# A change to a kernel

A Trainium2 kernel in Tile. Each change is traced through the code before it is run; then its result is given, and at the end why.

## The reference

~~~python
import numpy as np
def setup_inputs():
    batch, seq, dim = 32, 512, 1024
    return {
        "x": np.random.randn(batch, seq, dim).astype(np.float32),
        "divisor": float(dim),
    }
def reference(x: np.ndarray, divisor: float) -> np.ndarray:
    return (np.sum(x, axis=-1) / divisor).astype(np.float32)
import numpy as _np_drawn
_drawn = setup_inputs
def setup_inputs():
    _np_drawn.random.seed(247205658)
    return _drawn()
~~~

## The kernel

This version passes the check below.

~~~python
import copy
import dataclasses
from contextlib import ExitStack
import concourse.bass as bass
import concourse.tile as tile
from concourse import bass_utils, mybir
from concourse._compat import with_exitstack
F32 = mybir.dt.float32
ADD = mybir.AluOpType.add
COPY = mybir.ActivationFunctionType.Copy
AX = mybir.AxisListType.X
SP = mybir.EngineType.SP
def start_loads_at_once(nc):
    first, body = nc.main_func.blocks[0], nc.main_func.blocks[1]
    loads = []
    for i in body.instructions:
        if i.engine == SP:
            if type(i).__name__ != "InstDMACopy" or (i.sync_info and i.sync_info.on_wait):
                break
            loads.append(i)
    names = {i.name for i in loads}
    assert names
    body.instructions = [i for i in body.instructions if i.name not in names]
    at = next(
        k for k, i in enumerate(first.instructions) if i.engine == SP and type(i).__name__ == "InstDrain"
    )
    first.instructions = first.instructions[:at] + loads + first.instructions[at:]
def with_sync(i, on_wait=None, on_update=None):
    s = i.sync_info
    return copy.replace(
        i,
        sync_info=mybir.SyncInfo(
            on_wait=s.on_wait if on_wait is None else on_wait,
            on_update=s.on_update if on_update is None else on_update,
        ),
    )
def latest_wait_first(nc):
    def rank(i, w):
        own = {"DVE": "DVE_", "Activation": "Activation_", "SP": "DVE_", "Pool": "DVE_"}
        if w.ant_name.startswith("DMAHW") and i.engine != SP:
            return 0
        return 1 if w.ant_name.startswith(own.get(str(i.engine).split(".")[-1], "?")) else 2
    for block in nc.main_func.blocks[1:2]:
        block.instructions = [
            with_sync(i, on_wait=tuple(sorted(i.sync_info.on_wait, key=lambda w: rank(i, w))))
            if i.sync_info and len(i.sync_info.on_wait) > 1
            else i
            for i in block.instructions
        ]
def close_while_storing(nc, landed):
    body, end = nc.main_func.blocks[1], nc.main_func.blocks[-1]
    store = [i for i in body.instructions if i.engine == SP and type(i).__name__ == "InstDMACopy"][-1]
    (lane,) = store.sync_info.on_update
    drain = end.instructions[0]
    assert drain.engine == SP and type(drain).__name__ == "InstDrain"
    needs = {w.id: w for w in drain.sync_info.on_wait}
    assert needs[lane.id].wait_value > lane.update_value
    needs[lane.id] = dataclasses.replace(
        needs[lane.id], wait_value=needs[lane.id].wait_value - lane.update_value
    )
    (done,) = [w for w in store.sync_info.on_wait if w.ant_name.startswith("DVE_")]
    assert needs[done.id].wait_value == done.wait_value
    del needs[done.id]
    own = dict(sync_type="semaphore", id=landed.num, ant_name=landed.name)
    add = mybir.SyncUpdate(update_mode="sem-add-imm", update_value=16, **own)
    sub = mybir.SyncUpdate(update_mode="sem-sub-imm", update_value=16, **own)
    last = nc.sync.wait_ge(landed, 16).ins
    assert nc.main_func.blocks[-1].instructions[-1].name == last.name
    body.instructions = [i for i in body.instructions if i.name != store.name]
    end.instructions = [
        with_sync(store, on_wait=store.sync_info.on_wait, on_update=(add,)),
        with_sync(drain, on_wait=tuple(needs.values())),
        *end.instructions[1:-1],
        with_sync(last, on_update=(sub,)),
    ]
@with_exitstack
def kernel_body(
    ctx: ExitStack,
    tc: tile.TileContext,
    x: bass.AP,
    divisor: float,
    out: bass.AP,
):
    nc = tc.nc
    landed = nc.alloc_semaphore("landed")
    nc.at_finalize(start_loads_at_once)
    nc.at_finalize(latest_wait_first)
    nc.at_finalize(lambda nc: close_while_storing(nc, landed))
    xf = x.flatten_outer_dims()
    N, D = xf.shape
    P = nc.NUM_PARTITIONS
    scale = 1.0 / float(divisor)
    J = N // P
    assert J * P == N
    F, L = 16, 16
    M = J - F - L
    W = M + L
    x_first = bass.AP(tensor=x.tensor, offset=0, ap=[[F * D, P], [D, F], [1, D]])
    x_main = bass.AP(tensor=x.tensor, offset=P * F * D, ap=[[W * D, P], [D, M], [1, D]])
    x_last = bass.AP(tensor=x.tensor, offset=P * F * D + M * D, ap=[[W * D, P], [D, L], [1, D]])
    o_first = bass.AP(tensor=out.tensor, offset=0, ap=[[F, P], [1, F]])
    o_main = bass.AP(tensor=out.tensor, offset=P * F, ap=[[W, P], [1, M]])
    o_last = bass.AP(tensor=out.tensor, offset=P * F + M, ap=[[W, P], [1, L]])
    first = [(2, 0), (14, 0)]
    main = [(16, 0)] * 4 + [(16, 4), (16, 7)]
    last = [(9, 4), (4, 2), (2, 1)]
    assert sum(n for n, _ in first) == F
    assert sum(n for n, _ in main) == M and sum(n for n, _ in last) == L - 1
    pad = ctx.enter_context(tc.tile_pool(name="pad", bufs=1))
    pad.tile([P, 224], F32, name="pad")
    bulk = ctx.enter_context(tc.tile_pool(name="bulk", bufs=3))
    one = ctx.enter_context(tc.tile_pool(name="one", bufs=1))
    psum = ctx.enter_context(tc.tile_pool(name="junk", bufs=4, space=bass.MemoryType.PSUM))
    c = 512
    t2 = one.tile([P, 2, D], F32, name="t2")
    pa = one.tile([P, c], F32, name="pa")
    pb = one.tile([P, D - c + 16], F32, name="pb")[:, : D - c + 2]
    res0 = one.tile([P, F], F32, name="res0")
    res = one.tile([P, M], F32, name="res")
    fin = one.tile([P, L], F32, name="fin")
    nc.gpsimd.memset(pb[:, D - c :], 0.0)
    def load(dst, src):
        tc.keep_in_program_order(nc.sync.dma_start(out=dst, in_=src))
    def act_sum(dst, src, by=1.0):
        junk = psum.tile([P, D], F32, name="junk")
        nc.scalar.activation(junk, src, COPY, scale=by, accum_out=dst)
    def dve_mean(dst, src, by=scale):
        h = src.shape[-1] // 2
        nc.vector.tensor_tensor_reduce(
            out=src[:, :h], in0=src[:, :h], in1=src[:, h:], scale=by, scalar=0.0,
            op0=ADD, op1=ADD, accum_out=dst,
        )
    for loads, src, dst in ((first, x_first, res0), (main, x_main, res)):
        j = 0
        for rows, on_act in loads:
            t = bulk.tile([P, 16, D], F32, name="t")
            load(t[:, :rows, :], src[:, j : j + rows, :])
            d = rows - on_act
            for i in range(d, rows):
                act_sum(dst[:, j + i : j + i + 1], t[:, i, :])
            nc.vector.reduce_sum(out=dst[:, j : j + d], in_=t[:, :d, :], axis=AX)
            j += rows
        nc.gpsimd.tensor_scalar_mul(out=dst, in0=dst, scalar1=scale)
    j = 0
    for rows, on_act in last:
        t = t2 if rows == 2 else bulk.tile([P, 16, D], F32, name="t")[:, :rows, :]
        load(t, x_last[:, j : j + rows, :])
        d = rows - on_act
        for i in range(rows):
            if i < d:
                dve_mean(fin[:, j + i : j + i + 1], t[:, i, :])
            else:
                act_sum(fin[:, j + i : j + i + 1], t[:, i, :], by=scale)
        j += rows
    load(pa, x_last[:, j, :c])
    load(pb[:, : D - c], x_last[:, j, c:])
    tc.keep_in_program_order(nc.sync.dma_start(out=o_first, in_=res0))
    tc.keep_in_program_order(nc.sync.dma_start(out=o_main, in_=res))
    dve_mean(pb[:, D - c : D - c + 1], pa, by=1.0)
    dve_mean(fin[:, j:], pb)
    tc.keep_in_program_order(nc.sync.dma_start(out=o_last, in_=fin))
_INS = ['x', 'divisor']
_OUTS = [((32, 512), 'float32')]
_NUMBERS = {'divisor': 1024.0}
def kernel(**inputs):
    import numpy as _np
    import concourse.bacc as _bacc
    import concourse.tile as _tile
    from concourse import mybir as _mybir
    from concourse.bass_utils import run_bass_kernel_spmd as _run
    nc = _bacc.Bacc("TRN2", target_bir_lowering=False, num_devices=1)
    arrays, args = {}, []
    for name in _INS:
        if name in _NUMBERS:
            args.append(_NUMBERS[name])
            continue
        a = _np.ascontiguousarray(inputs[name])
        if a.dtype.kind in "iu":
            a = a.astype(_np.int64)
        arrays[f"in_{name}_dram"] = a
        args.append(nc.dram_tensor(f"in_{name}_dram", a.shape, _mybir.dt.from_np(a.dtype), kind="ExternalInput").ap())
    for i, (shape, dtype) in enumerate(_OUTS):
        dt = _mybir.dt.from_np(_np.dtype(dtype))
        args.append(nc.dram_tensor(f"out_{i}_dram", shape, dt, kind="ExternalOutput").ap())
    with _tile.TileContext(nc) as tc:
        kernel_body(tc, *args)
    r = _run(nc, [arrays], core_ids=[0])
    got = tuple(r.results[0][f"out_{i}_dram"] for i in range(len(_OUTS)))
    return got[0]
~~~

## The check

Each version is built for the chip and then run in the instruction-level simulator with its race detector on. The run must end, and the outputs must be finite and agree with the reference within bounds. A version can fail by a data race, a semaphore race, a deadlock, NaN or inf, wrong values, a read of memory that it has not written, or a refusal by the build. The simulator fills memory that was never written with NaN and refuses most reads of bytes that still belong to an earlier tile. Tile gives a tile its slot at its first write; tiles of one tag take their slots in the order in which the code first writes them, while other ready work may be reordered; a deadlock over slots is found when the kernel is built.

## Change 1, to the kernel above

~~~diff
--- before.py
+++ after.py
@@ -10,6 +10,8 @@
 COPY = mybir.ActivationFunctionType.Copy
 AX = mybir.AxisListType.X
 SP = mybir.EngineType.SP
+DVE = mybir.EngineType.DVE
+POOL = mybir.EngineType.Pool
 def start_loads_at_once(nc):
     first, body = nc.main_func.blocks[0], nc.main_func.blocks[1]
     loads = []
@@ -26,7 +28,7 @@
     )
     first.instructions = first.instructions[:at] + loads + first.instructions[at:]
 def with_sync(i, on_wait=None, on_update=None):
-    s = i.sync_info
+    s = i.sync_info or mybir.SyncInfo(on_wait=(), on_update=())
     return copy.replace(
         i,
         sync_info=mybir.SyncInfo(
@@ -49,29 +51,48 @@
         ]
 def close_while_storing(nc, landed):
     body, end = nc.main_func.blocks[1], nc.main_func.blocks[-1]
+    own = dict(sync_type="semaphore", id=landed.num, ant_name=landed.name)
+    def update(mode, value):
+        return (mybir.SyncUpdate(update_mode=mode, update_value=value, **own),)
     store = [i for i in body.instructions if i.engine == SP and type(i).__name__ == "InstDMACopy"][-1]
     (lane,) = store.sync_info.on_update
-    drain = end.instructions[0]
+    (done,) = [w for w in store.sync_info.on_wait if w.ant_name.startswith("DVE_")]
+    others = tuple(w for w in store.sync_info.on_wait if w.id != done.id)
+    result = [i for i in body.instructions if i.engine == DVE and i.sync_info and i.sync_info.on_update][-1]
+    (count,) = result.sync_info.on_update
+    assert (count.id, count.update_mode, count.update_value) == (done.id, "sem-inc", 1)
+    drain, *rest = end.instructions
     assert drain.engine == SP and type(drain).__name__ == "InstDrain"
     needs = {w.id: w for w in drain.sync_info.on_wait}
     assert needs[lane.id].wait_value > lane.update_value
     needs[lane.id] = dataclasses.replace(
         needs[lane.id], wait_value=needs[lane.id].wait_value - lane.update_value
     )
-    (done,) = [w for w in store.sync_info.on_wait if w.ant_name.startswith("DVE_")]
     assert needs[done.id].wait_value == done.wait_value
-    del needs[done.id]
-    own = dict(sync_type="semaphore", id=landed.num, ant_name=landed.name)
-    add = mybir.SyncUpdate(update_mode="sem-add-imm", update_value=16, **own)
-    sub = mybir.SyncUpdate(update_mode="sem-sub-imm", update_value=16, **own)
-    last = nc.sync.wait_ge(landed, 16).ins
+    needs[done.id] = dataclasses.replace(done, wait_value=done.wait_value - 1)
+    def first(engine, among):
+        i = next(i for i in among if i.engine == engine)
+        assert type(i).__name__ == "InstDrain"
+        return i
+    enter, gather = first(SP, rest), first(POOL, rest)
+    last = nc.sync.wait_ge(landed, 17).ins
     assert nc.main_func.blocks[-1].instructions[-1].name == last.name
-    body.instructions = [i for i in body.instructions if i.name != store.name]
+    body.instructions = [
+        with_sync(i, on_update=update("sem-inc", 1)) if i.name == result.name else i
+        for i in body.instructions
+        if i.name != store.name
+    ]
+    issued = dataclasses.replace(done, id=landed.num, ant_name=landed.name, wait_value=1)
     end.instructions = [
-        with_sync(store, on_wait=store.sync_info.on_wait, on_update=(add,)),
-        with_sync(drain, on_wait=tuple(needs.values())),
-        *end.instructions[1:-1],
-        with_sync(last, on_update=(sub,)),
+        with_sync(drain, on_wait=others),
+        enter,
+        with_sync(store, on_wait=(issued,), on_update=update("sem-add-imm", 16)),
+        *(
+            with_sync(i, on_wait=tuple(needs.values())) if i.name == gather.name else i
+            for i in rest
+            if i.name not in (enter.name, last.name)
+        ),
+        with_sync(last, on_update=update("sem-sub-imm", 17)),
     ]
 @with_exitstack
 def kernel_body(
~~~

### Trace

1. The diff, in order.
 - New constants `DVE`, `POOL`: engine types only.
 - `with_sync`: an instruction whose `sync_info` is empty now gets an empty one.
 - `close_while_storing`, head: `update` helper on `landed`; `done`, `others`, `result`, `count` are looked up; `drain, *rest` splits the end block.
 - The `DVE_` wait in `needs` is kept at one less instead of deleted.
 - `enter` and `gather`: the first SP and first Pool instruction of `rest`, both asserted drains.
 - The final wait goes from 16 to 17, the subtraction from 16 to 17.
 - `result` increments `landed` instead of its `DVE_` semaphore; the store waits for `landed` >= 1.
 - The end block becomes drain(others), enter, store, the rest with `needs` on `gather`, last.
 - No tile, slot, bank, shape or index changes.

2. Which instruction is `result`? The last DVE instruction in the body with an update. The DVE chain ends with `dve_mean(pb[:, D - c : D - c + 1], pa, by=1.0)` and then `dve_mean(fin[:, j:], pb)`, j = 9+4+2 = 15. The second reads pb, including the column that the first writes, so it comes after it. The kept check `needs[done.id].wait_value == done.wait_value` says that the o_last store already waited for the final DVE count, call it V. Thus the instruction that raises the count to V is the last one updating, which is `result`. The new assert on id, mode and value 1 agrees with that.

3. DVE counts after the change. Before: V increments. Now: V-1 on `DVE_`, one on `landed`. Does anything still wait for V? Candidates are the o_last store and the SP drain: the first now waits on `issued`, the second's wait is dropped and reappears on `gather` as V-1. No tile is allocated after `result`, and o_first and o_main read res0 and res, which `result` does not touch. V-1 is reachable, so neither wait hangs.

4. Does `landed` >= 1 cover all of fin? Columns 0 to 14 written by DVE: j=0 batch has d=5, j=9 batch d=2, j=13 batch d=1; the rest come from ScalarE. Column 15 comes from `result`. Same-engine order alone is not visibility, but `result` reads the pb column of the immediately preceding DVE operation, and Tile generates the semaphore wait for that read-after-write. That wait is for V-1 if the pa reduction is the predecessor. Could another fin reduction be scheduled between the two? Even then, the Trainium skill's VectorE page says that a following op does not start until the pipe empties and calls the queue strict FIFO; the increment is attached to `result` and fires on its completion, behind all earlier writes. fin columns 0 to 14 are therefore written by that point.

5. ScalarE's columns: the 4+2+1 `act_sum` writes into fin. The store's remaining waits, `others`, go onto `drain`, which stands before `enter` and the store on SP. A wait on that sequencer's earlier instruction blocks everything after it, so the store is issued after the Activation count is reached. That closes the reads of ScalarE's columns.

6. `landed` by value. Start 0; `result` gives 1; the store is issued, its completion adds 16, giving 17; last waits for 17 and subtracts 17, leaving 0. Can other increments satisfy `>= 1`? The only other source is the store itself, which is issued after that wait. Can 17 be met by a partial set? The total of all increments is exactly 17, so both must be complete. The subtraction rides on the instruction that waits for both. The skill's DMA rule asks for a dedicated semaphore that is 0 at first DMA use and waits in multiples of 16. Here it is 1 at first use and the wait is 17. The stated mechanism is additive increments, and the arithmetic above is sound; whether a checker enforces the rule is not shown. This remains a risk.

7. Tail order and the semaphore clears. The barrier and clear instructions in `rest` are not printed. Old order: SP's store and drain together waited for everything but that store's own completion, then SP entered the barrier. New order: SP enters after `others` only; Pool's drain now carries all of `needs`. Could a clear by Pool or a later engine overtake a pending increment? Pool cannot pass its first barrier drain until every DMA lane (o_last's lane reduced by its former update), ScalarE, Pool and DVE at V-1 are reached. Any engine past the barrier needs Pool's arrival. The final DVE instruction no longer increments `DVE_`, so no late increment exists there.

8. Could a clear overtake a pending wait? `result` may still wait on `DVE_` when Pool's drain passes, but DVE's own barrier drain follows `result` and goes idle only after it. SP's waits on Tile semaphores all sit before `enter`; its store waits on `landed`, separately allocated. In the passing code `landed` needed its own subtraction, which matches its not being in the cleared set.

9. Does replacing `on_wait` on `gather` discard a barrier wait? `with_sync` keeps updates but replaces waits. The added `i.sync_info or ...` is needed only for an instruction with none; store, drain, last and result all have sync info (the old calls or the new assertion read it). `gather` is the only remaining caller in this function. That points to a bare drain with nothing to lose, although its fields are not printed. `enter` is kept unmodified.

10. Deadlock? SP signals at `enter`, then waits for `result`. `result` depends on loads pa and pb, issued earlier on SP, on Pool's memset of pb, which stands before `gather`, and on DVE's own counts. DVE does not need the barrier before `result`. Pool waits for `needs`, which contains neither the store's completion nor V. No cycle results.

11. Block list handling. `rest` is copied before `last` is created; the filter on `last.name` is then harmless, and `last` is appended once. `enter` is filtered from the tail and placed once. The store is removed from the body and placed once; `result` keeps its name and position. `copy.replace` and `dataclasses.replace` are used on the same kinds as before. `drain` with `others` sheds waits, and `gather` takes at most as many semaphores as the former drain plus one.

12. Data in flight: fin is not reused, and the store's completion is covered by the last wait. The other loads and the o_first and o_main stores are covered by lane waits on Pool, and the barrier passes that on to SP.

13. Weighing: no certain fault appears. The riskiest new access is the store's read of fin, closed by `issued` at 1 together with `with_sync(drain, on_wait=others)`. The residual risk is the mixed DVE and DMA use of `landed` and the unprinted barrier. The forecast is a pass.

Verdict before the run: it passes the check (chance of passing: 77 in 100).

### Result

The version passed the check. It also gave the right result on a Trainium2 chip.

## Why change 1 passed

A near version deadlocked:

~~~text
DeadlockException: Deadlock detected!
simulate(): machine quiescent with 5 timeline(s) still parked — deadlock:
  Core 0: SP is stuck at I-200 (Drain, just before kernel.py:182): DVE_49 (Sem104) is 17 and must be >= 18. Everything found on this core that adds to it has run; DVE I-266 (ISA, kernel.py:150) is the last in program order.
  Core 0: PE is stuck at I-204 (EventSemaphore): barrier_Pool_Activation_PE_DVE_SP_release (Sem97) is 0 and must be >= 1. PL I-211 (EventSemaphore, just before kernel.py:206) would add 4, but comes 1 instruction after I-210, where PL is stuck; 1 more instruction would add to it.
[cut]
~~~

From that version to this one:

~~~diff
--- before.py
+++ after.py
@@ -58,5 +58,5 @@
     (lane,) = store.sync_info.on_update
     (done,) = [w for w in store.sync_info.on_wait if w.ant_name.startswith("DVE_")]
-    others = tuple(w for w in store.sync_info.on_wait if w is not done)
+    others = tuple(w for w in store.sync_info.on_wait if w.id != done.id)
     result = [i for i in body.instructions if i.engine == DVE and i.sync_info and i.sync_info.on_update][-1]
     (count,) = result.sync_info.on_update
~~~

The easiest place to break was the wait left on SP's `drain`. `result` no longer increments the `DVE_` semaphore. It increments `landed`, so the `DVE_` count ends one short of `done.wait_value`. Any wait for the old value left in the program can never be met.

The passing line is `others = tuple(w for w in store.sync_info.on_wait if w.id != done.id)`. It drops that wait by semaphore id before `with_sync(drain, on_wait=others)`. The store then waits for `landed` at 1, and `gather` waits for `done.wait_value - 1`.

The near version wrote `w is not done`. Its message shows SP stuck at a Drain because DVE_49 "is 17 and must be >= 18", with everything that adds to it already run. So the old wait for 18 survived the filter. Likely each read of `on_wait` gives new objects, so identity never matched. PE waits for a barrier release behind a stuck Pool instruction, likely because SP never reached `enter`.

The rule comes from the code and the message: when an increment moves to another semaphore, every wait for its last count must be moved with it, lowered or removed.

The rest holds by arithmetic. `landed` receives 1 and then 16, `last` waits for 17 and subtracts 17, and the store is issued only after the 1. The result was also right on the chip.

The trace in hindsight. The forecast was right. Steps 3, 5 and 6 decided it: V-1 on the `DVE_` semaphore, `others` before the store, and 1 + 16 = 17 on `landed`. Step 5 took the content of `others` on trust and never tested the filter by id, which is the line that the near version broke.

Step 4 is false where it says the VectorE page "calls the queue strict FIFO"; the TensorE and PSUM pages say that. Its "fin columns 0 to 14 are therefore written" holds for the columns among them that DVE writes, in the reordered case too, since the increment is attached to `result` and fires on its completion, behind all earlier DVE writes; ScalarE's columns are left to step 5.

Steps 7 to 9 rested on the unprinted barrier. The result settles the doubt in step 6 about a wait for 17.

To carry over. When a hook moves an instruction's increment to another semaphore, list every wait for the old final count and check that each is removed or lowered, and that the filter doing so compares semaphore ids rather than Python object identity.
